# Top-k rounds paced by time budgets and anchored on Vector instructions, query and output splits moved to GpSimd, and output-projection weights loaded ahead in the sparse-attention layer

A Trainium2 kernel in Tile, reviewed for correctness before it was run.

## The reference

~~~python
import math
import jax, jax.numpy as jnp
from jax import lax
import numpy as np
D_MODEL = 1024
BATCH = 1
SEQ = 512
DEPTH = 2
N_MIXERS = 2
N_A = (DEPTH + 1) // 2
N_B = DEPTH // 2
MLA_HEADS = 16
MLA_Q_RANK = 512
MLA_KV_RANK = 256
MLA_NOPE = 64
MLA_ROPE = 32
MLA_V = 64
MLA_IN = MLA_Q_RANK + MLA_KV_RANK + MLA_ROPE
DSA_HEADS = 16
DSA_KV_HEADS = 4
DSA_GROUP = DSA_HEADS // DSA_KV_HEADS
DSA_HEAD_DIM = 64
IDX_HEADS = 8
IDX_DIM = 64
TOPK_MAX = 256
DSA_IN = (DSA_HEADS * DSA_HEAD_DIM + 2 * DSA_KV_HEADS * DSA_HEAD_DIM
          + IDX_HEADS * IDX_DIM + IDX_DIM + IDX_HEADS)
MEM_LEN = 256
XA_HEADS = 4
XA_HEAD_DIM = D_MODEL // XA_HEADS
FFN_HIDDEN = -(-8 * D_MODEL // (3 * 256)) * 256
REL_BUCKETS = 32
REL_MAX_DIST = 128
Q_BLOCK = 128
ROPE_BASE = 10000.0
LN_EPS = 1e-5
RMS_EPS = 1e-6
ALPHA = (2 * DEPTH) ** 0.25
BETA = (8 * DEPTH) ** -0.25
kernel_name = "hybrid_mla_dsa_deepnorm_block"
def layer_norm(x, g, b):
    x32 = x.astype(jnp.float32)
    mu = jnp.mean(x32, axis=-1, keepdims=True)
    var = jnp.mean(jnp.square(x32 - mu), axis=-1, keepdims=True)
    y = (x32 - mu) * lax.rsqrt(var + LN_EPS) * g.astype(jnp.float32) + b.astype(jnp.float32)
    return y.astype(x.dtype)
def rms_norm(x, g):
    x32 = x.astype(jnp.float32)
    y = x32 * lax.rsqrt(jnp.mean(jnp.square(x32), axis=-1, keepdims=True) + RMS_EPS)
    return (y * g.astype(jnp.float32)).astype(x.dtype)
def apply_rope(x, pos):
    r = x.shape[-1]
    inv_freq = ROPE_BASE ** (-jnp.arange(0, r, 2, dtype=jnp.float32) / r)
    ang = pos.astype(jnp.float32)[..., None] * inv_freq
    cos = jnp.cos(ang)[:, :, None, :]
    sin = jnp.sin(ang)[:, :, None, :]
    x32 = x.astype(jnp.float32)
    x1, x2 = x32[..., : r // 2], x32[..., r // 2:]
    out = jnp.concatenate([x1 * cos - x2 * sin, x1 * sin + x2 * cos], axis=-1)
    return out.astype(x.dtype)
def t5_bucket(dist):
    max_exact = REL_BUCKETS // 2
    n = jnp.maximum(dist, 0)
    nf = jnp.maximum(n, 1).astype(jnp.float32)
    large = max_exact + (jnp.log(nf / max_exact) / math.log(REL_MAX_DIST / max_exact)
                         * (REL_BUCKETS - max_exact)).astype(jnp.int32)
    large = jnp.minimum(large, REL_BUCKETS - 1)
    return jnp.where(n < max_exact, n, large)
def to_blocks(a, nb):
    return jnp.moveaxis(a.reshape(a.shape[0], nb, Q_BLOCK, *a.shape[2:]), 1, 0)
def from_blocks(a):
    a = jnp.moveaxis(a, 0, 1)
    return a.reshape(a.shape[0], a.shape[1] * a.shape[2], *a.shape[3:])
gather_rows = jax.vmap(lambda table, idx: table[idx])
def dense_causal_attention(q, k, v, scale):
    s_len = q.shape[1]
    nb = s_len // Q_BLOCK
    key_idx = jnp.arange(s_len)
    def one_block(args):
        q_blk, start = args
        logits = jnp.einsum('bqhd,bkhd->bhqk', q_blk, k).astype(jnp.float32) * scale
        q_idx = start + jnp.arange(Q_BLOCK)
        causal = key_idx[None, :] <= q_idx[:, None]
        logits = jnp.where(causal[None, None], logits, -jnp.inf)
        p = jax.nn.softmax(logits, axis=-1).astype(v.dtype)
        return jnp.einsum('bhqk,bkhd->bqhd', p, v)
    out = lax.map(one_block, (to_blocks(q, nb), jnp.arange(nb) * Q_BLOCK))
    return from_blocks(out)
def mla_mixer(x, pos, w_in, q_norm, w_uq, kv_norm, w_ukv, w_o):
    b, s, _ = x.shape
    h = x @ w_in
    c_q = h[..., :MLA_Q_RANK]
    c_kv = h[..., MLA_Q_RANK:MLA_Q_RANK + MLA_KV_RANK]
    k_rope = h[..., MLA_Q_RANK + MLA_KV_RANK:]
    q = (rms_norm(c_q, q_norm) @ w_uq).reshape(b, s, MLA_HEADS, MLA_NOPE + MLA_ROPE)
    q = jnp.concatenate([q[..., :MLA_NOPE], apply_rope(q[..., MLA_NOPE:], pos)], axis=-1)
    kv = (rms_norm(c_kv, kv_norm) @ w_ukv).reshape(b, s, MLA_HEADS, MLA_NOPE + MLA_V)
    k_nope, v = kv[..., :MLA_NOPE], kv[..., MLA_NOPE:]
    k_rope = apply_rope(k_rope[:, :, None, :], pos)
    k = jnp.concatenate([k_nope, jnp.broadcast_to(k_rope, (b, s, MLA_HEADS, MLA_ROPE))], axis=-1)
    out = dense_causal_attention(q, k, v, (MLA_NOPE + MLA_ROPE) ** -0.5)
    return out.reshape(b, s, MLA_HEADS * MLA_V) @ w_o
def dsa_mixer(x, pos, rel_bias, w_in, w_o):
    b, s, _ = x.shape
    nb = s // Q_BLOCK
    topk = min(TOPK_MAX, s // 4)
    h = x @ w_in
    o1 = DSA_HEADS * DSA_HEAD_DIM
    o2 = o1 + DSA_KV_HEADS * DSA_HEAD_DIM
    o3 = o2 + DSA_KV_HEADS * DSA_HEAD_DIM
    o4 = o3 + IDX_HEADS * IDX_DIM
    o5 = o4 + IDX_DIM
    q = h[..., :o1].reshape(b, s, DSA_HEADS, DSA_HEAD_DIM)
    k = h[..., o1:o2].reshape(b, s, DSA_KV_HEADS, DSA_HEAD_DIM)
    v = h[..., o2:o3].reshape(b, s, DSA_KV_HEADS, DSA_HEAD_DIM)
    q_idx = h[..., o3:o4].reshape(b, s, IDX_HEADS, IDX_DIM)
    k_idx = h[..., o4:o5]
    w_idx = h[..., o5:] * (IDX_HEADS ** -0.5)
    key_idx = jnp.arange(s)
    def one_block(args):
        q_blk, qi_blk, wi_blk, pos_blk, start = args
        t_idx = start + jnp.arange(Q_BLOCK)
        causal = key_idx[None, :] <= t_idx[:, None]
        dots = jnp.einsum('bqhd,bkd->bqhk', qi_blk, k_idx).astype(jnp.float32) * (IDX_DIM ** -0.5)
        score = jnp.einsum('bqh,bqhk->bqk', wi_blk.astype(jnp.float32), jax.nn.relu(dots))
        score = jnp.where(causal[None], score, -jnp.inf)
        _, sel = lax.top_k(score, topk)
        sel_ok = sel <= t_idx[None, :, None]
        k_sel = gather_rows(k, sel)
        v_sel = gather_rows(v, sel)
        pos_sel = gather_rows(pos, sel)
        qg = q_blk.reshape(b, Q_BLOCK, DSA_KV_HEADS, DSA_GROUP, DSA_HEAD_DIM)
        logits = jnp.einsum('bqngd,bqknd->bqngk', qg, k_sel).astype(jnp.float32) * (DSA_HEAD_DIM ** -0.5)
        bucket = t5_bucket(pos_blk[:, :, None] - pos_sel)
        bias = rel_bias[bucket].astype(jnp.float32)
        bias = bias.reshape(b, Q_BLOCK, topk, DSA_KV_HEADS, DSA_GROUP).transpose(0, 1, 3, 4, 2)
        logits = jnp.where(sel_ok[:, :, None, None, :], logits + bias, -jnp.inf)
        p = jax.nn.softmax(logits, axis=-1).astype(v.dtype)
        o = jnp.einsum('bqngk,bqknd->bqngd', p, v_sel)
        return o.reshape(b, Q_BLOCK, DSA_HEADS * DSA_HEAD_DIM)
    out = lax.map(one_block, (to_blocks(q, nb), to_blocks(q_idx, nb), to_blocks(w_idx, nb),
                              to_blocks(pos, nb), jnp.arange(nb) * Q_BLOCK))
    return from_blocks(out) @ w_o
def memory_cross_attention(x, mem, w_q, w_kv, w_o):
    b, s, _ = x.shape
    m = mem.shape[1]
    q = (x @ w_q).reshape(b, s, XA_HEADS, XA_HEAD_DIM)
    kv = (mem @ w_kv).reshape(b, m, 2, XA_HEADS, XA_HEAD_DIM)
    k, v = kv[:, :, 0], kv[:, :, 1]
    logits = jnp.einsum('bshd,bmhd->bhsm', q, k).astype(jnp.float32) * (XA_HEAD_DIM ** -0.5)
    p = jax.nn.softmax(logits, axis=-1).astype(v.dtype)
    o = jnp.einsum('bhsm,bmhd->bshd', p, v)
    return o.reshape(b, s, D_MODEL) @ w_o
def swiglu_ffn(x, w_in, w_down):
    h = x @ w_in
    g, u = h[..., :FFN_HIDDEN], h[..., FFN_HIDDEN:]
    return (jax.nn.silu(g) * u) @ w_down
def setup_inputs(seed: int = 0) -> dict:
    key = jax.random.key(seed)
    ks = jax.random.split(key, 24)
    f32 = jnp.float32
    def w(k, shape, fan_in, scale=1.0):
        return jax.random.normal(k, shape, f32) * (fan_in ** -0.5) * scale
    x = jax.random.normal(ks[0], (BATCH, SEQ, D_MODEL), f32)
    mem = jax.random.normal(ks[1], (BATCH, MEM_LEN, D_MODEL), f32)
    offset = jax.random.randint(ks[2], (BATCH, 1), 0, 1024, dtype=jnp.int32)
    positions = (offset + jnp.arange(SEQ, dtype=jnp.int32)[None, :]).astype(jnp.int32)
    rel_bias = jax.random.normal(ks[3], (REL_BUCKETS, DSA_HEADS), f32) * 0.5
    return {
        "x": x,
        "mem": mem,
        "positions": positions,
        "rel_bias": rel_bias,
        "mla_w_in": w(ks[4], (N_A, D_MODEL, MLA_IN), D_MODEL),
        "mla_q_norm": 1.0 + 0.01 * jax.random.normal(ks[5], (N_A, MLA_Q_RANK), f32),
        "mla_w_uq": w(ks[6], (N_A, MLA_Q_RANK, MLA_HEADS * (MLA_NOPE + MLA_ROPE)), MLA_Q_RANK),
        "mla_kv_norm": 1.0 + 0.01 * jax.random.normal(ks[7], (N_A, MLA_KV_RANK), f32),
        "mla_w_ukv": w(ks[8], (N_A, MLA_KV_RANK, MLA_HEADS * (MLA_NOPE + MLA_V)), MLA_KV_RANK),
        "mla_w_o": w(ks[9], (N_A, MLA_HEADS * MLA_V, D_MODEL), MLA_HEADS * MLA_V, BETA),
        "dsa_w_in": w(ks[10], (N_B, D_MODEL, DSA_IN), D_MODEL),
        "dsa_w_o": w(ks[11], (N_B, DSA_HEADS * DSA_HEAD_DIM, D_MODEL), DSA_HEADS * DSA_HEAD_DIM, BETA),
        "xa_w_q": w(ks[12], (DEPTH, D_MODEL, D_MODEL), D_MODEL),
        "xa_w_kv": w(ks[13], (DEPTH, D_MODEL, 2 * D_MODEL), D_MODEL),
        "xa_w_o": w(ks[14], (DEPTH, D_MODEL, D_MODEL), D_MODEL, BETA),
        "ffn_w_in": w(ks[15], (DEPTH, D_MODEL, 2 * FFN_HIDDEN), D_MODEL),
        "ffn_w_down": w(ks[16], (DEPTH, FFN_HIDDEN, D_MODEL), FFN_HIDDEN, BETA),
        "ln_g": 1.0 + 0.01 * jax.random.normal(ks[17], (DEPTH, 3, D_MODEL), f32),
        "ln_b": 0.01 * jax.random.normal(ks[18], (DEPTH, 3, D_MODEL), f32),
    }
def reference(x, mem, positions, rel_bias, mla_w_in, mla_q_norm, mla_w_uq, mla_kv_norm,
              mla_w_ukv, mla_w_o, dsa_w_in, dsa_w_o, xa_w_q, xa_w_kv, xa_w_o,
              ffn_w_in, ffn_w_down, ln_g, ln_b):
    for i in range(DEPTH):
        j = i // N_MIXERS
        if i % N_MIXERS == 0:
            y = mla_mixer(x, positions, mla_w_in[j], mla_q_norm[j], mla_w_uq[j],
                          mla_kv_norm[j], mla_w_ukv[j], mla_w_o[j])
        else:
            y = dsa_mixer(x, positions, rel_bias, dsa_w_in[j], dsa_w_o[j])
        x = layer_norm(ALPHA * x + y, ln_g[i, 0], ln_b[i, 0])
        y = memory_cross_attention(x, mem, xa_w_q[i], xa_w_kv[i], xa_w_o[i])
        x = layer_norm(ALPHA * x + y, ln_g[i, 1], ln_b[i, 1])
        y = swiglu_ffn(x, ffn_w_in[i], ffn_w_down[i])
        x = layer_norm(ALPHA * x + y, ln_g[i, 2], ln_b[i, 2])
    return x
_drawn_inputs = setup_inputs
def setup_inputs(seed=0):
    import zlib
    import numpy as np
    out = dict(_drawn_inputs(seed))
    spreads = {}
    factors = {'mla_q_norm': 8.0, 'mla_kv_norm': 8.0}
    for name, (base, spread) in spreads.items():
        noise = np.random.default_rng([zlib.crc32(name.encode()), seed]).standard_normal(out[name].shape)
        drawn = base * np.exp(spread * noise) if base else spread * noise
        out[name] = __import__('jax').numpy.asarray(drawn.astype(out[name].dtype))
    for name, factor in factors.items():
        out[name] = (out[name] * factor).astype(out[name].dtype)
    return out
~~~

## The kernel before

This version passed the check below.

Parts that the change does not touch are left out, as marked.

~~~python
import math
from contextlib import ExitStack
import numpy as np
import concourse.bass as bass
import concourse.tile as tile
from concourse import mybir
from concourse.masks import make_identity
from concourse._compat import with_exitstack
F32 = mybir.dt.float32
FR = mybir.dt.float32r
I32 = mybir.dt.int32
AF = mybir.ActivationFunctionType
ALU = mybir.AluOpType
AX = mybir.AxisListType
PSUM = bass.MemoryType.PSUM
DRAM = bass.MemoryType.DRAM
P = 128
S = 512
D = 1024
NT = S // P
NK = D // P
MEM = 256
FFN = 2816
NJ = FFN // P
FFN_GROUPS = ((0, 4), (4, 8), (8, 12), (12, 16), (16, 22))
NG = len(FFN_GROUPS) - 1
FS = FFN_GROUPS[NG][0] * P
ALPHA = 4.0 ** 0.25
LN_EPS = 1e-5
RMS_EPS = 1e-6
BIG = 2.0 ** 100
TOPK = 128
GW = 640
WARM = 8
INV_FREQ = [1.0, 0.5623413324356079, 0.3162277638912201, 0.17782793939113617,
# ... lines 36 to 38 left out
BUCKET_LO = [0, 1, 2, 3, 4, 5, 6, 7, 8, 9, 10, 11, 12, 13, 14, 15, 16, 19, 21, 24, 27, 31, 35, 40,
# ... lines 40 to 57 left out
def tile_hybrid_mla_dsa_deepnorm_block(ctx: ExitStack, tc: tile.TileContext, A: dict, out: bass.AP):
    nc = tc.nc
    cp = ctx.enter_context(tc.tile_pool(name="cp", bufs=1))
    wp = ctx.enter_context(tc.tile_pool(name="wp", bufs=5))
    tp = ctx.enter_context(tc.tile_pool(name="tp", bufs=2))
    pp = ctx.enter_context(tc.tile_pool(name="pp", bufs=4, space=PSUM))
    dp = ctx.enter_context(tc.tile_pool(name="dp", bufs=1, space=DRAM))
# ... lines 65 to 68 left out
    def t2(dt=F32, shape=(P, 512)):
        return tp.tile(list(shape), dt, tag="t2", name=nm("t2"), bufs=39)
    def t8(dt=FR, shape=(P, 4, 512)):
        return tp.tile(list(shape), dt, tag="t8", name=nm("t8"), bufs=9)
    def small(n=1):
        return tp.tile([P, n], F32, tag="sm", name=nm("sm"), bufs=32)
    def bank(tag, shape=(P, 512)):
        return pp.tile(list(shape), F32, tag=tag, name=nm("ps"))
    def split(h, l, src, eng=None):
        nc.scalar.copy(h, src)
        (eng or nc.vector).tensor_tensor(l, src, h.bitcast(F32), op=ALU.subtract)
# ... lines 80 to 83 left out
    def chunk(src, shape, eng=None):
        n = int(np.prod(shape[1:]))
        raw = wp.tile([P, 1024], F32, tag="raw", name=nm("raw"), bufs=3)
        nc.sync.dma_start(raw[:, :n], src)
        h = wp.tile([P, 1024], FR, tag="wh", name=nm("wh"))
        l = wp.tile([P, 1024], FR, tag="wl", name=nm("wl"))
# ... lines 90 to 93 left out
        return (h[:, :n].rearrange("p (k m) -> p k m", k=k), l[:, :n].rearrange("p (k m) -> p k m", k=k))
    def mm3(ps, st, mv, start, stop, more=False):
        nc.tensor.matmul(ps, st[0], mv[0], start=start, stop=False, skip_group_check=more)
        nc.tensor.matmul(ps, st[0], mv[1], start=False, stop=False, skip_group_check=more)
        nc.tensor.matmul(ps, st[1], mv[0], start=False, stop=stop, skip_group_check=more)
    ident = cp.tile([P, P], F32, name="ident")
    make_identity(nc, ident)
    warm = pp.tile([P, 512], F32, tag="b", name="warm")
    for _ in range(WARM):
        nc.tensor.matmul(warm[:, 0:P], ident, ident, start=True, stop=True)
    identr = cp.tile([P, P], FR, name="identr")
    nc.vector.tensor_copy(identr, ident)
    identn = cp.tile([P, P], FR, name="identn")
# ... lines 107 to 111 left out
    cst = cp.tile([P, 8], F32, name="cst")
    mhalf = cp.tile([P, 1], F32, name="mhalf")
    nc.gpsimd.memset(mhalf, -0.5)
    X = [None, None]
    def x_of(tt):
        return X[tt // 2][:, tt % 2]
    def load_x(src):
        for i in range(2):
            X[i] = t8(F32, (P, 2, D))
            nc.sync.dma_start(X[i], src[2 * P * i:2 * P * i + 2 * P, :].rearrange("(t p) d -> p t d", p=P))
    xsp = dp.tile([S, D], F32, name="xsp")
    scr = dp.tile([5, 16, P, GW], F32, name="scr")
    vscr = dp.tile([16, GW], F32, name="vscr")
    flag = cp.tile([1, 1], I32, name="flag")
    ones = cp.tile([P, 1], F32, name="ones")
    nc.gpsimd.memset(ones, 1.0)
    def hi_lo(src, rows, cols):
        res = []
        for op, arg in ((ALU.arith_shift_right, 16), (ALU.bitwise_and, 0xFFFF)):
# ... lines 131 to 137 left out
    raw_w = [wp.tile([P, 4, 256], F32, tag="raw", name=nm("raw"), bufs=3) for _ in range(2)]
# ... lines 139 to 147 left out
    NR, NC = 73, 7
    def general_bias():
# ... lines 150 to 170 left out
        with tc.If(r != 0):
# ... lines 172 to 187 left out
            for qt in range(NT):
                c0 = 127 + 384 - 128 * qt
                for kb in range(qt + 1):
                    ks = slice(P * kb, P * kb + P)
                    g.tensor_scalar(d, kh[:, ks], -1.0, qh[:, qt:qt + 1], op0=ALU.mult, op1=ALU.add)
                    g.tensor_scalar(e, kl[:, ks], -1.0, ql[:, qt:qt + 1], op0=ALU.mult, op1=ALU.add)
                    g.tensor_scalar(d, d, 65536.0, None, op0=ALU.mult)
                    g.tensor_tensor(d, d, e, op=ALU.add)
                    g.memset(ge[0], 1.0)
                    for b in range(32):
                        now, nxt = ge[b % 2], ge[(b + 1) % 2]
                        if b < 31:
                            g.tensor_scalar(nxt, d, float(BUCKET_LO[b + 1]), None, op0=ALU.is_ge)
                            g.tensor_tensor(now, now, nxt, op=ALU.subtract)
                        for c in range(4):
                            dst = acc[c] if b == 0 else tmp
                            g.tensor_tensor(dst, now.unsqueeze(1).broadcast_to((P, 4, P)),
                                            relv[:, b, 4 * c:4 * c + 4].unsqueeze(2).broadcast_to((P, 4, P)), op=ALU.mult)
                            if b:
                                g.tensor_tensor(acc[c], acc[c], tmp, op=ALU.add)
                    for c in range(4):
                        g.dma_start(scr[1 + qt, 4 * c:4 * c + 4, :, c0 + P * kb:c0 + P * kb + P].rearrange("h p k -> p h k"),
                                    acc[c])
        yield
    def bias_table():
# ... lines 213 to 219 left out
        for oh, (lo, hi) in zip(ohs, cols):
            pb = bank("a")
            nc.tensor.matmul(pb[0:16, 0:hi - lo], relb[0:32, 0:16], oh[0:32, 0:hi - lo], start=True, stop=True)
            vb = t2()
            nc.scalar.mul(vb[0:16, 0:hi - lo], pb[0:16, 0:hi - lo], 8.0)
# ... lines 225 to 230 left out
    def rstd_of(var, scale, eps):
        a = small()
        nc.gpsimd.tensor_scalar(a, var, scale, eps, op0=ALU.mult, op1=ALU.add)
        b = small()
        nc.gpsimd.tensor_tensor(b, a, mhalf, op=ALU.pow)
        return b
    def k_of(tiles, k):
        h, l = tiles[k // 4]
        return h[:, k % 4], l[:, k % 4]
    def load_ln(i, j):
        gb = t8(F32, (P, 2, D))
        nc.sync.dma_start(gb[:, 0], A["ln_g"][i, j:j + 1].broadcast_to((P, D)))
        nc.sync.dma_start(gb[:, 1], A["ln_b"][i, j:j + 1].broadcast_to((P, D)))
        return gb
    LASTS = (((0, 512), (512, 1024)), ((0, 704), (704, 1024)))
    TAIL = ((0, 256), (256, 512))
    class Norm:
        def __init__(self, gb, last=False, spill=False):
            self.gb, self.last, self.spill = gb, last, spill
            self.stats = {}
            self.XT = None if last else [(t8(), t8()) for _ in range(2)]
        def stat(self, tt, n, c0=0, c1=512):
            if tt not in self.stats:
# ... lines 254 to 258 left out
        def finish(self, tt):
            mv = small(2)
            nc.vector.bn_aggr(mv, self.stats[tt][:, 0:6 * self.ns[tt]].rearrange("p (a b) -> p a b", b=6))
            rs = rstd_of(mv[:, 1:2], 1.0, LN_EPS)
            if self.last:
                for (c0, c1), eng in zip(LASTS[tt == NT - 1], (nc.vector, nc.gpsimd)):
                    sl = slice(c0, c1)
                    nc.vector.scalar_tensor_tensor(x_of(tt)[:, sl], x_of(tt)[:, sl], mv[:, 0:1], self.gb[:, 0, sl],
                                                   op0=ALU.subtract, op1=ALU.mult)
                for (c0, c1), eng in zip(LASTS[tt == NT - 1], (nc.vector, nc.gpsimd)):
                    sl = slice(c0, c1)
                    if eng is nc.vector:
                        eng.scalar_tensor_tensor(x_of(tt)[:, sl], x_of(tt)[:, sl], rs, self.gb[:, 1, sl],
                                                 op0=ALU.mult, op1=ALU.add)
                    else:
                        nc.scalar.mul(x_of(tt)[:, sl], x_of(tt)[:, sl], rs)
                        eng.tensor_tensor(x_of(tt)[:, sl], x_of(tt)[:, sl], self.gb[:, 1, sl], op=ALU.add)
                    nc.sync.dma_start(out[P * tt:P * tt + P, sl], x_of(tt)[:, sl])
                return
            for n in range(2):
                sl = slice(512 * n, 512 * n + 512)
                nc.vector.scalar_tensor_tensor(x_of(tt)[:, sl], x_of(tt)[:, sl], mv[:, 0:1], self.gb[:, 0, sl],
                                               op0=ALU.subtract, op1=ALU.mult)
                nc.vector.scalar_tensor_tensor(x_of(tt)[:, sl], x_of(tt)[:, sl], rs, self.gb[:, 1, sl],
                                               op0=ALU.mult, op1=ALU.add)
                pt = bank("b", (P, 4, P))
                for k in range(4):
                    nc.tensor.transpose(pt[:, k], x_of(tt)[:, 512 * n + P * k:512 * n + P * k + P], ident)
                h, l = self.XT[n]
                split(h[:, :, P * tt:P * tt + P], l[:, :, P * tt:P * tt + P], pt)
            if self.spill:
                nc.sync.dma_start(xsp[P * tt:P * tt + P, :], x_of(tt))
    def residual(ps, tt, n, first, c0=0, c1=512):
        x = x_of(tt)[:, 512 * n + c0:512 * n + c1]
        ps = ps[:, c0:c1]
        if first:
            nc.vector.scalar_tensor_tensor(x, x, ALPHA, ps, op0=ALU.mult, op1=ALU.add)
        else:
            nc.vector.tensor_tensor(x, x, ps, op=ALU.add)
    def out_proj(src, w, kc, norm, first):
        nk = 2 * kc
        for n in range(2):
            ws = [chunk(w(n, c), (P, 2, 512)) for c in range(kc)] if n else None
            if n == 0:
                ps = [bank("b") for _ in range(NT)]
                for c in range(kc):
                    wh, wl = chunk(w(n, c), (P, 2, 512))
                    for i in range(2):
                        k = 2 * c + i
                        sh, sl = src(k)
                        for tt in range(NT):
                            ts_ = slice(P * tt, P * tt + P)
                            mm3(ps[tt], (sh[:, ts_], sl[:, ts_]), (wh[:, i], wl[:, i]), k == 0, k == nk - 1)
                for tt in range(NT):
                    residual(ps[tt], tt, n, first)
                    if norm:
                        norm.stat(tt, n)
            else:
                for tt in range(NT):
                    ts_ = slice(P * tt, P * tt + P)
                    parts = TAIL if norm.last and tt == NT - 1 else ((0, 512),)
                    for c0, c1 in parts:
                        p1 = bank("b")
                        for k in range(nk):
                            sh, sl = src(k)
                            wh, wl = ws[k // 2]
                            mm3(p1[:, c0:c1], (sh[:, ts_], sl[:, ts_]), (wh[:, k % 2, c0:c1], wl[:, k % 2, c0:c1]), k == 0, k == nk - 1)
                        if tt and c0 == 0:
                            norm.finish(tt - 1)
                        residual(p1, tt, n, first, c0, c1)
                        norm.stat(tt, n, c0, c1)
                norm.finish(NT - 1)
    HALVES = ((0, 256), (256, 512))
    def proj(ps, w, XT, cols):
        for k in range(NK):
            xh, xl = k_of(XT, k)
            mm3(ps[:, cols[0]:cols[1]], (w[0][:, k], w[1][:, k]),
                (xh[:, cols[0]:cols[1]], xl[:, cols[0]:cols[1]]), k == 0, k == NK - 1)
    def proj_tiles(ws, XT, halves):
        pss = [bank("a") for _ in ws]
        if halves:
            for cols in HALVES:
                for ps, w in zip(pss, ws):
                    proj(ps, w, XT, cols)
        else:
            for ps, w in zip(pss, ws):
                proj(ps, w, XT, (0, 512))
        return pss
    class Softmax:
        def __init__(self, parts):
            self.parts = parts
            self.nb, self.sm = small(4), small(4)
        def exp(self, i, src, scale, in1=None):
            Sx, nb = self.parts[i], self.nb[:, i:i + 1]
            if in1 is not None:
                nc.vector.tensor_tensor_reduce(out=Sx, in0=src, in1=in1, op0=ALU.add, op1=ALU.min,
                                               scale=-scale, scalar=3e38, accum_out=nb)
                src, scale = Sx, -1.0
            else:
                nc.vector.tensor_reduce(nb, src, axis=AX.X, op=ALU.max)
                nc.vector.tensor_scalar(nb, nb, -scale, None, op0=ALU.mult)
            nc.scalar.activation(Sx, src, AF.Exp, bias=nb, scale=scale, accum_out=self.sm[:, i:i + 1])
        def bcast(self, dst):
            rc = small(4)
            nc.vector.reciprocal(rc, self.sm)
            nc.gpsimd.tensor_copy(dst, rc.unsqueeze(2).broadcast_to((P, 4, 64)))
            return self.parts
        def normalise(self):
            rc = small(4)
            nc.vector.reciprocal(rc, self.sm)
            for i, Sx in enumerate(self.parts):
                nc.vector.tensor_scalar(Sx, Sx, rc[:, i:i + 1], None, op0=ALU.mult)
            return self.parts
    def ts_of(tt):
        return slice(P * tt, P * tt + P)
    XT = [(t8(), t8()) for _ in range(2)]
    ckv8 = t8()
    ckv = (ckv8[:, 0:2], ckv8[:, 2:4])
    cq = (t8(), t8())
    def trig():
        posf, ang, kk = t2(), t2(), t2()
        nc.vector.tensor_copy(posf, posi)
        nc.vector.tensor_scalar(ang, posf, cst[:, 0:1], None, op0=ALU.mult)
        two_pi = 2 * math.pi
        pieces = []
        rest = two_pi
        for _ in range(2):
            e = math.frexp(rest)[1]
            q = math.ldexp(math.floor(math.ldexp(rest, 11 - e)), e - 11)
            pieces.append(q)
            rest -= q
        pieces.append(rest)
        MAGIC = 1.5 * 2.0 ** 23
        for sh in (20, 10, 0):
            s = 2.0 ** sh
            if sh:
                nc.vector.tensor_scalar(kk, ang, 1.0 / (two_pi * s), MAGIC, op0=ALU.mult, op1=ALU.add)
            else:
                nc.vector.tensor_scalar(kk, ang, 1.0 / two_pi, cst[:, 1:2], op0=ALU.mult, op1=ALU.add)
                nc.vector.tensor_scalar(kk, kk, MAGIC, None, op0=ALU.add)
            nc.vector.tensor_scalar(kk, kk, MAGIC, None, op0=ALU.subtract)
            for q in pieces:
                nc.vector.scalar_tensor_tensor(ang, kk, -q * s, ang, op0=ALU.mult, op1=ALU.add)
            yield
        nc.vector.tensor_scalar(ang, ang, cst[:, 2:3], math.pi, op0=ALU.add, op1=ALU.min)
        nc.vector.tensor_scalar(ang, ang, -math.pi, None, op0=ALU.max)
        nc.scalar.activation(TK, ang, AF.Sin)
        nc.vector.tensor_copy(T0[64:96], TK[0:32])
        nc.scalar.copy(T0[96:128], TK[64:96])
        nc.vector.tensor_copy(T1[0:32], TK[0:32])
        nc.scalar.copy(T1[32:64], TK[64:96])
        yield
    TK, T0, T1 = t2(), t2(), t2()
    nc.gpsimd.memset(T0[0:64], 1.0)
    nc.gpsimd.memset(T1[64:128], 1.0)
    ps2 = [bank("b") for _ in range(NT)]
    for c in range(4):
        h, l = XT[c // 2]
        rx, rw = raw_x[c // 2], raw_w[c // 2]
        if c % 2 == 0:
            wh = wp.tile([P, 4, 256], FR, tag="wh", name=nm("wh"))
            wl = wp.tile([P, 4, 256], FR, tag="wl", name=nm("wl"))
# ... lines 421 to 456 left out
    MSC = 96.0 ** -0.5
    wts = {}
    V = {}
    OF = {}
# ... lines 461 to 528 left out
    def mla_scores(h, q):
# ... lines 530 to 533 left out
        for qt in range(NT):
            n = P * (qt + 1)
            N = max(n, 256)
# ... lines 537 to 541 left out
    def mla_t(h, sx):
# ... lines 543 to 547 left out
        PT = []
# ... lines 549 to 560 left out
        return PT
    def mla_pv(h, PT):
        pr, e = h // 2, h % 2
        of, rb = OF[pr]
# ... lines 565 to 591 left out
    for h in range(16):
        PT = mla_t(h, Ss.pop(h))
# ... lines 594 to 606 left out
    def load_mem():
        m = []
        for c in range(2):
            raw = wp.tile([P, 4, 256], F32, tag="raw", name=nm("raw"), bufs=3)
# ... lines 611 to 634 left out
    def cross(i, XT, m, kv0):
        OT = []
        kvs = {0: kv0}
        def q_proj(hd):
            ws = [chunk(A["xa_q"][i, 2 * hd + dt], (P, NK, P)) for dt in range(2)]
            pq = proj_tiles(ws, XT, hd == 0)
            Q = []
# ... lines 642 to 657 left out
        def pv(hd, sx):
            Ss = sx.normalise()
            Vt = kvs[hd][1]
            PT = []
# ... lines 662 to 676 left out
        Q = q_proj(0)
        for hd in range(4):
            Ss = scores(hd, Q)
            if hd < 3:
                Q = q_proj(hd + 1)
# ... lines 682 to 684 left out
    def sp_operands(e, o):
# ... lines 686 to 693 left out
        g.tensor_tensor(s34[:, lo], e[:, lo], e[:, hi], op=ALU.subtract)
        g.tensor_tensor(s34[:, hi], o[:, lo], s12[:, hi], op=ALU.subtract)
        s12h, s12l, s34h, s34l = t2(FR), t2(FR), t2(FR), t2(FR)
        split(s12h, s12l, s12)
        split(s34h, s34l, s34)
        return {"A11": (a11[:, lo], a11[:, hi]), "A12": (oh[:, lo], ol[:, lo]), "A22": (oh[:, hi], ol[:, hi]),
                "S1": (s12h[:, lo], s12l[:, lo]), "S2": (s12h[:, hi], s12l[:, hi]),
                "S3": (s34h[:, lo], s34l[:, lo]), "S4": (s34h[:, hi], s34l[:, hi])}
    def sp_weights(src):
        r1, r2, r3 = t8(F32), t8(F32), t8(F32)
        nc.sync.dma_start(r1, src[:, 0:4])
        nc.sync.dma_start(r2, src[:, 4:8])
        def half(r, i):
            return r[:, 2 * i:2 * i + 2].rearrange("p a b -> p (a b)")
        B11, B12, B22, B21, T2, T3 = half(r1, 0), half(r1, 1), half(r2, 0), half(r2, 1), half(r3, 0), half(r3, 1)
        g = nc.gpsimd
        g.tensor_tensor(T3, B22, B12, op=ALU.subtract)
        g.tensor_tensor(B12, B12, B11, op=ALU.subtract)
        g.tensor_tensor(T2, B22, B12, op=ALU.subtract)
        return {"B11": B11, "T1": B12, "B22": B22, "B21": B21, "T2": T2, "T3": T3}
    def sp_steps(pairs, W, touched):
        c1, c2 = [bank("b"), bank("b")], [bank("b"), bank("b")]
        def radd(ps, tt, n):
            x = x_of(tt)[:, 512 * n:512 * n + 512]
            if (tt, n) in touched:
                nc.vector.tensor_tensor(x, x, ps, op=ALU.add)
            else:
                nc.vector.scalar_tensor_tensor(x, x, ALPHA, ps, op0=ALU.mult, op1=ALU.add)
                touched.add((tt, n))
        prods = (("A11", "B11", c1, True, (0, 0)), ("A12", "B21", c2, True, (0, 0)),
                 ("S2", "T2", c1, False, (0, 1)), ("S1", "T1", c2, True, (2, 1)),
                 ("S4", "B22", c2, False, (0, 1)), ("S3", "T3", c1, False, (2, 1)),
                 ("A22", "T4", c1, False, (2, 0)))
        for op, wn, ps, start, (t0, n) in prods:
            h = wp.tile([P, 1024], FR, tag="wh", name=nm("wh"))
            l = wp.tile([P, 1024], FR, tag="wl", name=nm("wl"))
            split(h, l, W[wn])
            if wn == "B21":
                nc.gpsimd.tensor_tensor(W["B21"], W["B21"], W["T2"], op=ALU.subtract)
                W["T4"] = W["B21"]
            yield
            for t in range(2):
                ts_ = slice(P * t, P * t + P)
                for i, pr in enumerate(pairs):
                    cs = slice(512 * i, 512 * i + 512)
                    mm3(ps[t], (pr[op][0][:, ts_], pr[op][1][:, ts_]), (h[:, cs], l[:, cs]),
                        start and i == 0, i == len(pairs) - 1, not start)
                radd(ps[t], t0 + t, n)
            yield
    def ffn(i, XT, norm_of, between=None):
# ... lines 744 to 750 left out
        H = []
        for gi, (j0, j1) in enumerate(FFN_GROUPS):
            last = gi == len(FFN_GROUPS) - 1
            if between:
                next(between, None)
            pairs = []
            if not last:
                W = sp_weights(A["ffn_dg"][i, gi])
            for j in range(j0, j1, 2):
                if j == 0:
                    pss = proj_tiles([chunk(A["ffn_in"][i, jj, gu], (P, NK, P)) for jj in (j, j + 1) for gu in range(2)],
                                     XT, True)
                    eo = [gate(pss[2 * jj], pss[2 * jj + 1]) for jj in range(2)]
                else:
                    eo = []
                    for jj in (j, j + 1):
                        pgu = []
                        for gu in range(2):
                            w = chunk(A["ffn_in"][i, jj, gu], (P, NK, P))
                            next(steps, None)
                            ps = bank("a")
                            proj(ps, w, XT, (0, 512))
                            next(steps, None)
                            pgu.append(ps)
                        eo.append(gate(*pgu))
                if last:
                    for sg in eo:
                        hh = (t2(FR), t2(FR))
                        split(hh[0], hh[1], sg)
                        H.append(hh)
                else:
                    pairs.append(sp_operands(*eo))
            if not last:
                steps = sp_steps(pairs, W, touched)
        norm = norm_of()
        out_proj(lambda k: H[k], lambda n, c: A["ffn_dl"][i, n, c], len(H) // 2, norm, False)
        return norm
    mem = load_mem()
    norm = Norm(load_ln(0, 0))
    out_proj(lambda k: OTs[k], lambda n, c: A["mla_o"][n, c], 4, norm, True)
    kv0 = xa_kv(0, 0, mem)
    OT = cross(0, norm.XT, mem, kv0)
    norm = Norm(load_ln(0, 1))
    out_proj(lambda k: OT[k], lambda n, c: A["xa_o"][0, n, c], 4, norm, True)
    norm = ffn(0, norm.XT, lambda: Norm(load_ln(0, 2), spill=True), general_bias())
    r = nc.values_load(flag[0:1, 0:1], engines=(mybir.EngineType.SP,), min_val=0, max_val=1)
    XT = norm.XT
    def stack_q(ps, QA, QB):
        nc.scalar.copy(QA[0:64], ps[0:64])
        nc.scalar.copy(QB[64:128], ps[64:128])
        nc.vector.tensor_tensor(QA[64:128], ps[0:64], QA[0:64].bitcast(F32), op=ALU.subtract)
        nc.vector.tensor_tensor(QB[0:64], ps[64:128], QB[64:128].bitcast(F32), op=ALU.subtract)
    wvs = [chunk(A["w_vi"][:, 264 * k0:264 * k1], (P, k1 - k0, 264)) for k0, k1 in ((0, 3), (3, 6), (6, 8))]
    VD = t8(FR, (P, 4, 4, P))
    wi = cp.tile([P, NT, 8], F32, name="wi")
    for tt in range(NT):
        pv = bank("a")
        ts_ = slice(P * tt, P * tt + P)
        for k in range(NK):
            xh, xl = k_of(XT, k)
            w = wvs[k // 3]
            mm3(pv[:, 0:264], (xh[:, ts_], xl[:, ts_]), (w[0][:, k % 3], w[1][:, k % 3]), k == 0, k == NK - 1)
        pv4 = pv[:, 0:256].rearrange("p (g d) -> p g d", g=4)
        split(VD[:, tt, :, 0:64], VD[:, tt, :, 64:128], pv4)
        nc.vector.tensor_scalar(wi[:, tt], pv[:, 256:264], 8.0 ** -0.5, None, op0=ALU.mult)
    (pk,) = proj_tiles([chunk(A["w_ki"], (P, NK, P))], XT, False)
    KIA, KIB = t2(FR), t2(FR)
    split(KIA, KIB, pk)
    masks = [None] + [t2() for _ in range(1, NT)]
    for j in range(4):
        (pq,) = proj_tiles([chunk(A["w_qi"][j], (P, NK, P))], XT, False)
        qi = (t2(FR), t2(FR))
        stack_q(pq, qi[0], qi[1])
        for qt in range(1, NT):
            n = P * (qt + 1)
            ts_ = slice(P * qt, P * qt + P)
            acc = masks[qt]
            for e in range(2):
                h = 2 * j + e
                ps = bank("b")
                nc.tensor.matmul(ps[:, :n], qi[e][:, ts_], KIA[:, :n], start=True, stop=False)
                nc.tensor.matmul(ps[:, :n], qi[e][:, ts_], KIB[:, :n], start=False, stop=True)
                rl = t2()
                nc.scalar.activation(rl[:, :n], ps[:, :n], AF.Relu, scale=0.125)
                if h == 0:
                    nc.vector.tensor_scalar(acc[:, :n], rl[:, :n], wi[:, qt, 0:1], None, op0=ALU.mult)
                else:
                    nc.vector.scalar_tensor_tensor(acc[:, :n], rl[:, :n], wi[:, qt, h:h + 1], acc[:, :n],
                                                   op0=ALU.mult, op1=ALU.add)
            if j == 3:
                nc.gpsimd.affine_select(out=acc[:, n - P:n], in_=acc[:, n - P:n], pattern=[[-1, P]],
                                        compare_op=ALU.is_ge, fill=-1e30, base=0, channel_multiplier=1)
    mk0f = t2()
    nc.gpsimd.memset(mk0f[:, 0:256], 0.0)
    nc.gpsimd.affine_select(out=mk0f[:, 0:256], in_=mk0f[:, 0:256], pattern=[[-1, 256]],
                            compare_op=ALU.is_ge, fill=-BIG, base=0, channel_multiplier=1)
    MK = t8()
    nc.vector.tensor_copy(MK[:, 0, 0:256], mk0f[:, 0:256])
    masks[0] = MK[:, 0]
    NTK, NTI = 4, 2
    KA, KB = [], []
    for j in range(2):
        (pk,) = proj_tiles([chunk(A["w_k"][j], (P, NK, P), nc.gpsimd)], XT, False)
        kt_ = t8()
        for e in range(2):
            ka, kb = kt_[:, 2 * e], kt_[:, 2 * e + 1]
            src = pk[64 * e:64 * e + 64]
            nc.scalar.copy(ka[64 * e:64 * e + 64], src)
            nc.scalar.copy(ka[64 - 64 * e:128 - 64 * e], src)
            ref = ka[64 * e:64 * e + 64].bitcast(F32)
            nc.vector.tensor_tensor(kb[64 * e:64 * e + 64], src, ref, op=ALU.subtract)
            nc.scalar.copy(kb[64 - 64 * e:128 - 64 * e], kb[64 * e:64 * e + 64].bitcast(F32))
            KA.append(ka)
            KB.append(kb)
    def topk(qt, its):
        n = P * (qt + 1)
        acc = masks[qt]
        for it in its:
            m8 = tp.tile([P, 8], F32, tag="m8", name=nm("m8"), bufs=4)
            nc.vector.max(out=m8, in_=acc[:, :n])
            nc.vector.match_replace(out=acc[:, :n], in_to_replace=m8, in_values=acc[:, :n], imm_value=-3e38)
        if its[-1] < TOPK // 8 - 1:
            return
        mk = MK[:, qt]
        nc.vector.tensor_scalar(mk[:, :n], acc[:, :n], -2e38, -BIG, op0=ALU.is_gt, op1=ALU.mult)
        masks[qt] = mk
    todo = [(qt, [i]) for qt in range(1, NT) for i in range(TOPK // 8)]
    Q = []
    for j in range(8):
        for _ in range(NTK):
            topk(*todo.pop(0))
        (pq,) = proj_tiles([chunk(A["w_q"][j], (P, NK, P), nc.gpsimd)], XT, False)
        if j < 4:
            if j % 2 == 0:
                qt8 = t8()
            qa, qb = qt8[:, 2 * (j % 2)], qt8[:, 2 * (j % 2) + 1]
        else:
            qa, qb = t2(FR), t2(FR)
        stack_q(pq, qa, qb)
        Q += [qa, qb]
    OTd = [(t2(FR), t2(FR)) for _ in range(NK)]
    def dsa_scores(qt, g):
        n = P * (qt + 1)
        N = max(n, 256)
        ts_ = slice(P * qt, P * qt + P)
        c0 = 127 + 384 - 128 * qt
        bt = t8(F32, (P, 4, 512))
        nc.sync.dma_start(bt[:, :, 0:n],
                          scr[bass.ds(r * (1 + qt), 1), 4 * g:4 * g + 4, :, c0:c0 + n].rearrange("a h p k -> p (a h) k"))
        sx = Softmax([bt[:, i, 0:n] for i in range(4)])
        for i in range(4):
            ps = bank("b")
            nc.tensor.matmul(ps[:, :N], identr, masks[qt][:, :N], start=True, stop=False)
            nc.tensor.matmul(ps[:, :N], Q[4 * g + i][:, ts_], KA[g][:, :N], start=False, stop=False)
            nc.tensor.matmul(ps[:, :N], Q[4 * g + i][:, ts_], KB[g][:, :N], start=False, stop=True)
            sx.exp(i, ps[:, :n], 0.125, bt[:, i, 0:n])
        return sx
    def dsa_t(qt, g, sx):
        rb = t2(F32, (P, 4, 64))
        Ss = sx.bcast(rb)
        PT = []
        for kb in range(qt + 1):
            pt = bank("a")
            for i in range(4):
                if qt < 2:
                    nc.tensor.matmul(pt[:, P * i:P * i + P], Ss[i][:, P * kb:P * kb + P], ident, start=(i == 0), stop=(i == 3))
                else:
                    nc.tensor.transpose(pt[:, P * i:P * i + P], Ss[i][:, P * kb:P * kb + P], ident)
            Ph, Pl = t2(FR), t2(FR)
            (split_pe if qt < 2 else split)(Ph, Pl, pt)
            PT.append((Ph, Pl))
        return rb, PT
    def dsa_pv(qt, g, rb, PT):
        ts_ = slice(P * qt, P * qt + P)
        po = bank("a")
        for kb in range(qt + 1):
            nc.tensor.matmul(po, VD[:, kb, g], PT[kb][0], start=(kb == 0), stop=False)
            nc.tensor.matmul(po, VD[:, kb, g], PT[kb][1], start=False, stop=(kb == qt))
        tmp = t2()
        nc.scalar.copy(tmp[0:64], po[64:128])
        OF = t2(F32, (P, 2, P))
        ov = po[0:64].rearrange("p (i j q) -> p i j q", j=2, q=P)
        tv = tmp[0:64].rearrange("p (i j q) -> p i j q", j=2, q=P)
        for e in range(2):
            nc.vector.tensor_tensor(OF[64 * e:64 * e + 64], ov[:, :, e], tv[:, :, e], op=ALU.add)
        pr_ = bank("a", (P, 2, P))
        for i in range(2):
            nc.tensor.transpose(pr_[:, i], rb[:, 2 * i:2 * i + 2].rearrange("p a b -> p (a b)"), ident)
        nc.vector.tensor_tensor(OF, OF, pr_, op=ALU.mult)
        for i in range(2):
            oh_, ol_ = OTd[2 * g + i]
            split(oh_[:, ts_], ol_[:, ts_], OF[:, i])
    items = [(qt, g) for qt in range(NT) for g in range(4)]
    LA = 12
    Ss, PT = {}, {}
    def run_s(i):
        if i < 16:
            Ss[i] = dsa_scores(*items[i])
    def run_t(i):
        PT[i] = dsa_t(*items[i], Ss.pop(i))
    run_s(0)
    run_s(1)
    run_t(0)
    for i in range(16):
        a = 1 if i < LA else 0
        if i != LA:
            run_s(i + 1 + a)
            run_t(i + a)
        dsa_pv(*items[i], *PT.pop(i))
        for _ in range(NTI):
            if todo:
                topk(*todo.pop(0))
    load_x(xsp)
    mem = load_mem()
    norm = Norm(load_ln(1, 0))
    out_proj(lambda k: OTd[k], lambda n, c: A["dsa_o"][n, c], 4, norm, True)
    kv0 = xa_kv(1, 0, mem)
    OT = cross(1, norm.XT, mem, kv0)
    norm = Norm(load_ln(1, 1))
    out_proj(lambda k: OT[k], lambda n, c: A["xa_o"][1, n, c], 4, norm, True)
    ffn(1, norm.XT, lambda: Norm(load_ln(1, 2), last=True))
def _fm(w):
    k, m = w.shape
    return w.reshape(k // P, P, m // P, P).transpose(2, 1, 0, 3).reshape(m // P, P, k)
def _tm(w, kk, n):
    k, m = w.shape
    return w.reshape(k // (P * kk), kk, P, m // n, n).transpose(3, 0, 2, 1, 4).reshape(m // n, k // (P * kk), P, kk * n)
def _quarters(w):
    w = w.reshape(NG, 2, 2, P, 2, 512)
    q = [w[:, :, a, :, b].transpose(0, 2, 1, 3) for a, b in ((0, 0), (0, 1), (1, 1), (1, 0))]
    return np.concatenate(q, 2)
def layout(inputs):
    I = {k: np.asarray(v) for k, v in inputs.items()}
    f = {}
    x = I["x"][0]
    f["x"] = x
    f["xT"] = x.T.reshape(4, 2, P, S).transpose(0, 2, 1, 3).reshape(4, P, 1024)
    f["memT"] = I["mem"][0].T.reshape(2, 4, P, MEM).transpose(0, 2, 1, 3).reshape(2, P, 1024)
    f["positions"] = I["positions"]
    f["rel_bias"] = I["rel_bias"]
# ... lines 991 to 998 left out
    for h in range(16):
        nope, rope = uq[:, h, :64], uq[:, h, 64:]
        rs = [rope, rope[:, 16:], rope[:, :16]]
        cols += [nope] + rs if h % 2 == 0 else rs + [nope]
    uq = np.concatenate(cols, 1)
    f["w_uq"] = uq.reshape(4, P, 8, 256).transpose(2, 1, 0, 3).reshape(8, P, 1024)
# ... lines 1005 to 1011 left out
    f["w_q"] = _fm(w[:, :1024])
    f["w_k"] = _fm(w[:, 1024:1280])
    f["w_vi"] = np.concatenate([w[:, 1280:1536], w[:, 2112:2120]], 1).reshape(8, P, 264).transpose(1, 0, 2).reshape(P, 8 * 264)
    f["w_qi"] = _fm(w[:, 1536:2048])
    f["w_ki"] = _fm(np.concatenate([w[:, 2048:2112], w[:, 2048:2112]], 1))[0]
    f["dsa_o"] = _tm(I["dsa_w_o"][0], 2, 512)
    f["xa_q"] = np.stack([_fm(I["xa_w_q"][i]) for i in range(2)])
    f["xa_k"] = np.stack([_fm(I["xa_w_kv"][i][:, :1024]) for i in range(2)])
# ... lines 1020 to 1026 left out
    f["consts"], f["onehot"] = _constants()
    return {k: np.ascontiguousarray(v) for k, v in f.items()}
def kernel(**inputs):
    import concourse.bacc as _bacc
    from concourse.bass_utils import run_bass_kernel_spmd as _run
    f = layout(inputs)
    nc = _bacc.Bacc("TRN2", target_bir_lowering=False, num_devices=1)
    arrays = {f"in_{k}_dram": v for k, v in f.items()}
    A = {k: nc.dram_tensor(f"in_{k}_dram", v.shape, mybir.dt.from_np(v.dtype), kind="ExternalInput").ap()
         for k, v in f.items()}
    out = nc.dram_tensor("out_0_dram", (S, D), F32, kind="ExternalOutput").ap()
    with tile.TileContext(nc) as tc:
        tile_hybrid_mla_dsa_deepnorm_block(tc, A, out)
    r = _run(nc, [arrays], core_ids=[0])
    return r.results[0]["out_0_dram"].reshape(1, S, D)
~~~

## The change

The change rebalances the engines in the sparse-attention layer. Top-k rounds start during the K projections, are handed out by a time budget per step, and are queued behind a chosen Vector instruction with `tc.issue_after` so that they do not delay the PSUM evacuations. Part of the query split and the hi/lo split of early attention outputs move to GpSimd. The first four weight chunks of the output projection are loaded and split during items 8 to 11, so `out_proj` can begin at once.

~~~diff
--- before.py
+++ after.py
@@ -294,16 +294,16 @@
         if first:
             nc.vector.scalar_tensor_tensor(x, x, ALPHA, ps, op0=ALU.mult, op1=ALU.add)
         else:
             nc.vector.tensor_tensor(x, x, ps, op=ALU.add)
-    def out_proj(src, w, kc, norm, first):
+    def out_proj(src, w, kc, norm, first, ready=()):
         nk = 2 * kc
         for n in range(2):
             ws = [chunk(w(n, c), (P, 2, 512)) for c in range(kc)] if n else None
             if n == 0:
                 ps = [bank("b") for _ in range(NT)]
                 for c in range(kc):
-                    wh, wl = chunk(w(n, c), (P, 2, 512))
+                    wh, wl = ready[c] if ready else chunk(w(n, c), (P, 2, 512))
                     for i in range(2):
                         k = 2 * c + i
                         sh, sl = src(k)
                         for tt in range(NT):
@@ -799,8 +799,16 @@
         nc.scalar.copy(QA[0:64], ps[0:64])
         nc.scalar.copy(QB[64:128], ps[64:128])
         nc.vector.tensor_tensor(QA[64:128], ps[0:64], QA[0:64].bitcast(F32), op=ALU.subtract)
         nc.vector.tensor_tensor(QB[0:64], ps[64:128], QB[64:128].bitcast(F32), op=ALU.subtract)
+    def stack_q_both(ps, QA, QB):
+        f = t2()
+        nc.scalar.copy(QB[64:128], ps[64:128])
+        low = nc.vector.tensor_tensor(QB[0:64], ps[64:128], QB[64:128].bitcast(F32), op=ALU.subtract)
+        nc.scalar.copy(QA[0:64], ps[0:64])
+        nc.scalar.copy(f[0:64], ps[0:64])
+        nc.gpsimd.tensor_tensor(QA[64:128], f[0:64], QA[0:64].bitcast(F32), op=ALU.subtract)
+        return low
     wvs = [chunk(A["w_vi"][:, 264 * k0:264 * k1], (P, k1 - k0, 264)) for k0, k1 in ((0, 3), (3, 6), (6, 8))]
     VD = t8(FR, (P, 4, 4, P))
     wi = cp.tile([P, NT, 8], F32, name="wi")
     for tt in range(NT):
@@ -846,23 +854,8 @@
                             compare_op=ALU.is_ge, fill=-BIG, base=0, channel_multiplier=1)
     MK = t8()
     nc.vector.tensor_copy(MK[:, 0, 0:256], mk0f[:, 0:256])
     masks[0] = MK[:, 0]
-    NTK, NTI = 4, 2
-    KA, KB = [], []
-    for j in range(2):
-        (pk,) = proj_tiles([chunk(A["w_k"][j], (P, NK, P), nc.gpsimd)], XT, False)
-        kt_ = t8()
-        for e in range(2):
-            ka, kb = kt_[:, 2 * e], kt_[:, 2 * e + 1]
-            src = pk[64 * e:64 * e + 64]
-            nc.scalar.copy(ka[64 * e:64 * e + 64], src)
-            nc.scalar.copy(ka[64 - 64 * e:128 - 64 * e], src)
-            ref = ka[64 * e:64 * e + 64].bitcast(F32)
-            nc.vector.tensor_tensor(kb[64 * e:64 * e + 64], src, ref, op=ALU.subtract)
-            nc.scalar.copy(kb[64 - 64 * e:128 - 64 * e], kb[64 * e:64 * e + 64].bitcast(F32))
-            KA.append(ka)
-            KB.append(kb)
     def topk(qt, its):
         n = P * (qt + 1)
         acc = masks[qt]
         for it in its:
@@ -874,20 +867,40 @@
         mk = MK[:, qt]
         nc.vector.tensor_scalar(mk[:, :n], acc[:, :n], -2e38, -BIG, op0=ALU.is_gt, op1=ALU.mult)
         masks[qt] = mk
     todo = [(qt, [i]) for qt in range(1, NT) for i in range(TOPK // 8)]
+    def rounds(us, anchor=None):
+        with tc.issue_after(anchor.ins) if anchor else ExitStack():
+            while todo and us > 0:
+                us -= (0.85, 1.19, 1.45)[todo[0][0] - 1]
+                topk(*todo.pop(0))
+    KA, KB = [], []
+    low = None
+    for j in range(2):
+        rounds(2.5, low)
+        (pk,) = proj_tiles([chunk(A["w_k"][j], (P, NK, P), nc.gpsimd)], XT, False)
+        kt_ = t8()
+        for e in range(2):
+            ka, kb = kt_[:, 2 * e], kt_[:, 2 * e + 1]
+            src = pk[64 * e:64 * e + 64]
+            nc.scalar.copy(ka[64 * e:64 * e + 64], src)
+            nc.scalar.copy(ka[64 - 64 * e:128 - 64 * e], src)
+            ref = ka[64 * e:64 * e + 64].bitcast(F32)
+            low = nc.vector.tensor_tensor(kb[64 * e:64 * e + 64], src, ref, op=ALU.subtract)
+            nc.scalar.copy(kb[64 - 64 * e:128 - 64 * e], kb[64 * e:64 * e + 64].bitcast(F32))
+            KA.append(ka)
+            KB.append(kb)
     Q = []
     for j in range(8):
-        for _ in range(NTK):
-            topk(*todo.pop(0))
+        rounds(4.2, low)
         (pq,) = proj_tiles([chunk(A["w_q"][j], (P, NK, P), nc.gpsimd)], XT, False)
         if j < 4:
             if j % 2 == 0:
                 qt8 = t8()
             qa, qb = qt8[:, 2 * (j % 2)], qt8[:, 2 * (j % 2) + 1]
         else:
             qa, qb = t2(FR), t2(FR)
-        stack_q(pq, qa, qb)
+        low = stack_q_both(pq, qa, qb)
         Q += [qa, qb]
     OTd = [(t2(FR), t2(FR)) for _ in range(NK)]
     def dsa_scores(qt, g):
         n = P * (qt + 1)
@@ -926,45 +939,52 @@
         for kb in range(qt + 1):
             nc.tensor.matmul(po, VD[:, kb, g], PT[kb][0], start=(kb == 0), stop=False)
             nc.tensor.matmul(po, VD[:, kb, g], PT[kb][1], start=False, stop=(kb == qt))
         tmp = t2()
-        nc.scalar.copy(tmp[0:64], po[64:128])
+        last = nc.scalar.copy(tmp[0:64], po[64:128])
         OF = t2(F32, (P, 2, P))
         ov = po[0:64].rearrange("p (i j q) -> p i j q", j=2, q=P)
         tv = tmp[0:64].rearrange("p (i j q) -> p i j q", j=2, q=P)
         for e in range(2):
-            nc.vector.tensor_tensor(OF[64 * e:64 * e + 64], ov[:, :, e], tv[:, :, e], op=ALU.add)
+            add = nc.vector.tensor_tensor(OF[64 * e:64 * e + 64], ov[:, :, e], tv[:, :, e], op=ALU.add)
         pr_ = bank("a", (P, 2, P))
         for i in range(2):
             nc.tensor.transpose(pr_[:, i], rb[:, 2 * i:2 * i + 2].rearrange("p a b -> p (a b)"), ident)
         nc.vector.tensor_tensor(OF, OF, pr_, op=ALU.mult)
         for i in range(2):
             oh_, ol_ = OTd[2 * g + i]
-            split(oh_[:, ts_], ol_[:, ts_], OF[:, i])
+            if qt < 3:
+                nc.gpsimd.tensor_copy(oh_[:, ts_], OF[:, i])
+                nc.gpsimd.tensor_tensor(ol_[:, ts_], OF[:, i], oh_[:, ts_].bitcast(F32), op=ALU.subtract)
+            else:
+                split(oh_[:, ts_], ol_[:, ts_], OF[:, i])
+        return last, add
     items = [(qt, g) for qt in range(NT) for g in range(4)]
     LA = 12
     Ss, PT = {}, {}
     def run_s(i):
         if i < 16:
             Ss[i] = dsa_scores(*items[i])
     def run_t(i):
         PT[i] = dsa_t(*items[i], Ss.pop(i))
+    wo = []
     run_s(0)
     run_s(1)
     run_t(0)
     for i in range(16):
         a = 1 if i < LA else 0
         if i != LA:
             run_s(i + 1 + a)
             run_t(i + a)
-        dsa_pv(*items[i], *PT.pop(i))
-        for _ in range(NTI):
-            if todo:
-                topk(*todo.pop(0))
+        last, add = dsa_pv(*items[i], *PT.pop(i))
+        rounds(3.0, add)
+        if 7 < i < 12:
+            with tc.issue_after(last.ins):
+                wo.append(chunk(A["dsa_o"][0, i - 8], (P, 2, 512), nc.gpsimd))
     load_x(xsp)
     mem = load_mem()
     norm = Norm(load_ln(1, 0))
-    out_proj(lambda k: OTd[k], lambda n, c: A["dsa_o"][n, c], 4, norm, True)
+    out_proj(lambda k: OTd[k], lambda n, c: A["dsa_o"][n, c], 4, norm, True, wo)
     kv0 = xa_kv(1, 0, mem)
     OT = cross(1, norm.XT, mem, kv0)
     norm = Norm(load_ln(1, 1))
     out_proj(lambda k: OT[k], lambda n, c: A["xa_o"][1, n, c], 4, norm, True)
~~~

## The check

The check is the build for the chip, then a run in the instruction-level simulator with its race detector on. The run must end, and the outputs must be finite and agree with the reference within bounds. The ways it can end:

A. it passes
B. a data race: two accesses to the same memory (SBUF, PSUM or DRAM) that nothing orders, a PSUM bank conflict among them
C. a semaphore race: a wait that different increments can meet, or an increment or clear that is not ordered with a wait and can change what the wait sees
D. deadlock or hang: instructions wait on each other for ever, whether the build finds the cycle, the simulator stops, or the run times out
E. NaN or inf turns up in an output or on the way
F. wrong values: finite, but they differ from the reference by more than the check allows
G. a read of memory that was never written or still holds another tile's data, or an access out of bounds
H. the build refuses the kernel: no space, an operand or instruction that the hardware rules do not allow, or a check of the builder such as low-precision accumulation
I. the chip stops the program with an error

## The review, before the run

**Top-k order against its readers.** `dsa_scores` reads `masks[qt]` when the code is traced, so all 16 rounds of a tile must be traced before its first use.
- K loop, `rounds(2.5, low)`: 0.85 per round gives 3 rounds, twice, so 6.
- Q loop, `rounds(4.2, low)`: j=0 and j=1 take 5 each, which ends qt=1 at exactly 16. j=2..5 take 4 each (1.19), which ends qt=2. j=6 and j=7 take 3 each (1.45), so 6 rounds of qt=3 are done.
- Item loop, `rounds(3.0, add)`: 3, 3, 3, 1, so `todo` is empty at i=3.
- Item 4 (qt=1) is traced at i=2, item 8 at i=6 and item 12 at i=10. Every mask is final by then.

**Slots of `t8` (9).** This is the tightest place. At j=2 the live tiles are XT (4), `VD`, `MK`, two `kt_` and the first `qt8`, nine in all. The second `qt8` must wait until XT is released, after the projection of j=7.
- The earlier version has the same shape and builds, because later ready work can run meanwhile.
- pq(2) and pq(3) hold two of the four "a" banks. j=4..7 rotate through the other two and write `t2` tiles.
- New edges: the rounds of j=3 now wait for `low` of j=2, and so are stuck until XT is free. No projection, weight chunk or `low` depends on a round, so XT is still released.
- The new `f` tiles of j=2 and j=3 come before j=4's `t2` tiles in tag order. `nc.scalar.copy(f[0:64], ps[0:64])` needs only pq, so it does not block them. No cycle.

**Slots of `t2` (39).** Each `f` lives only until its GpSimd subtract. In the item loop Q holds 8 and `OTd` 16. At i=11, 7 for PT[11] plus 9 for PT[12] would make 40. The last `Pl` waits for the `po` matmuls of item 11, which have a free "a" bank. This is as before, and `masks[3]` now ends sooner in trace order.

**Slots of `wh`/`wl` (5) and `raw` (3).** `wo` holds four of five. No visible code needs another before `out_proj`. Its n=1 chunks take the fifth and then those freed by n=0's matmuls. The fourth `raw` waits for the first split, which waits only for `last` of item 8. The part of `load_mem` left out cannot hold `wh` through the projection: two held there plus the four of `ws` would already have exceeded five before.

**Anchors.** Every `issue_after` edge points to an instruction traced earlier on the same engine: `low` and `add` on Vector, `last` on Scalar. The edges carry no data, and tile tracking still supplies the semaphores. `low` is None only for the first call, which takes `ExitStack()`.

**`stack_q_both`.** QA receives hi and lo of rows 0..63, and QB lo and hi of rows 64..127, the same layout as `stack_q`. GpSimd reads `f` and never PSUM, which the Trainium skill's PSUM page requires. Both its inputs start at partition 0. Only `f[0:64]` is written and read. The output starts at partition 64, a move between halves that the visible GpSimd code did not make before. Scalar now reads `ps[0:64]` while Vector may read `ps[64:128]`: different quadrants.

**Output split on GpSimd.** `tensor_copy` writes `oh_` as float32r and the subtract reads it back on the same partitions. GpSimd very probably wrote float32r already, through `chunk(..., nc.gpsimd)`. Rounding should match the Scalar copy. Any residue goes to `ol_`.

**`ready`.** `A["dsa_o"][0, i - 8]` for i=8..11 is c=0..3 with the same `(P, 2, 512)` view. Other callers pass nothing.

**Least trust:** `nc.gpsimd.tensor_tensor(QA[64:128], f[0:64], ...)`, for its partition move, and the nearby wait of the second `qt8`.

Chances: A 83%, B 2%, C 1%, D 5%, E 1%, F 3%, G 1%, H 4%, I 0%.
Forecast: A.

## The result

The version deadlocked.

~~~text
DeadlockException: Deadlock detected!
Tile t8_1582_11109 (needed by I-11111, InstTensorCopy from kernel.py::805) is waiting for a slot of tag 't8' of pool 'tp' (bufs=9); all of that tag's slots are held by t8_1386_10062, t8_1387_10063, t8_1388_10064, t8_1389_10065, t8_1449_10402, t8_1536_10860, t8_1544_10902, t8_1552_10951, t8_1562_11006.
Tile raw_1926_12353 (needed by I-12354, InstDMACopy from kernel.py::87) is waiting for a slot of tag 'raw' of pool 'wp' (bufs=3); all of that tag's slots are held by raw_1848_12089, raw_1873_12174, raw_1898_12259.
Tile ps_1621_11283 (needed by I-11284, InstMatmult from kernel.py::96) is waiting for a slot of tag 'a' of pool 'pp' (bufs=4); all of that tag's slots are held by ps_1581_11084, ps_1591_11134, ps_1600_11183, ps_1611_11235.
Tile ps_1661_11412 (needed by I-11413, InstMatmult from kernel.py::916) is waiting for a slot of tag 'b' of pool 'pp' (bufs=4); all of that tag's slots are held by ps_1654_11384, ps_1655_11390, ps_1656_11396, ps_1657_11402.
If the tiles on a line above must be live at the same time, raise bufs= for their tag or give some of them another tag.
  line 1058, in kernel: with tile.TileContext(nc) as tc:
~~~

## The repair

A later version passed the same check. Against the failing version:

~~~diff
--- before.py
+++ after.py
@@ -796,22 +796,22 @@
     r = nc.values_load(flag[0:1, 0:1], engines=(mybir.EngineType.SP,), min_val=0, max_val=1)
     XT = norm.XT
     def stack_q(ps, QA, QB):
         nc.scalar.copy(QA[0:64], ps[0:64])
         nc.scalar.copy(QB[64:128], ps[64:128])
         nc.vector.tensor_tensor(QA[64:128], ps[0:64], QA[0:64].bitcast(F32), op=ALU.subtract)
         nc.vector.tensor_tensor(QB[0:64], ps[64:128], QB[64:128].bitcast(F32), op=ALU.subtract)
     def stack_q_both(ps, QA, QB):
         f = t2()
+        nc.scalar.copy(f[0:64], ps[0:64])
         nc.scalar.copy(QB[64:128], ps[64:128])
         low = nc.vector.tensor_tensor(QB[0:64], ps[64:128], QB[64:128].bitcast(F32), op=ALU.subtract)
         nc.scalar.copy(QA[0:64], ps[0:64])
-        nc.scalar.copy(f[0:64], ps[0:64])
         nc.gpsimd.tensor_tensor(QA[64:128], f[0:64], QA[0:64].bitcast(F32), op=ALU.subtract)
         return low
     wvs = [chunk(A["w_vi"][:, 264 * k0:264 * k1], (P, k1 - k0, 264)) for k0, k1 in ((0, 3), (3, 6), (6, 8))]
     VD = t8(FR, (P, 4, 4, P))
     wi = cp.tile([P, NT, 8], F32, name="wi")
     for tt in range(NT):
         pv = bank("a")
         ts_ = slice(P * tt, P * tt + P)
         for k in range(NK):
~~~

## Which parts matter

Each of these was run through the same check:

- only the part of the repair at lines 805 to 805 (from `nc.scalar.copy(QB[64:128], ps[64:128])`) of the failing version: passed the check
- only the part of the repair at lines 808 to 808 (from `nc.scalar.copy(f[0:64], ps[0:64])`) of the failing version: was refused by the build ("  line 1057, in kernel: with tile.TileContext(nc) as tc:")

## Why

The fault lies in where `stack_q_both` first writes `f`. `f` has tag `t2`, and its only write, `nc.scalar.copy(f[0:64], ps[0:64])`, stands last of the four instructions that read `ps`. The three before it are `nc.scalar.copy(QB[64:128], ps[64:128])`, the Vector subtract into `QB[0:64]`, and `nc.scalar.copy(QA[0:64], ps[0:64])`. For j = 2 and j = 3 these three write the second `qt8`, which has tag `t8`.

**The holders of `t8`.** At j = 2 the nine slots hold XT (four), `VD`, `MK`, two `kt_` and the first `qt8`. The message lists nine holders, and the waiter `t8_1582` is stopped at line 805, the first write of the second `qt8`. XT was written earlier in the code and is released only after the projection of j = 7.

**Which trips are stuck.** Names count up by one per tile. From `ps_1581`, pq of j = 2, the names run `qt8` 1582, `f` 1583, four `m8`, three chunk tiles, then `ps_1591` for j = 3. The same counting gives `ps_1600` for j = 4, `ps_1611` for j = 5 and `ps_1621` for j = 6. So pq(2) to pq(5) hold all four "a" banks and pq(6) waits.

**The cycle.**
1. The copy into `f` of j = 2 is kept behind the stuck reads of the same `ps`.
2. For j = 4 and later, `qa` and `qb` also have tag `t2`. Tiles of one tag are first written in code order, so they come after `f` of j = 2 and j = 3.
3. pq(4) and pq(5) are therefore not evacuated, and pq(6) gets no bank.
4. The last projections never run, XT stays, and the second `qt8` gets no slot.

No line names `t2`. That fits a wait for order in that tag, not a shortage of its 39 slots. The old `stack_q` wrote no `t2` tile at j = 2 and j = 3, so j = 4 to 7 could pass the stuck trips and free XT. This also shows that Scalar and Vector work may pass a blocked instruction of another trip.

**The other lines of the message follow from this.** `ps_1654` to `ps_1657` are the banks of the first `dsa_scores`. Their `exp` writes `bt`, a `t8` tile that comes after the second `qt8` in tag order. `ps_1661` is the first bank of the next `dsa_scores`. The `raw` line comes from `chunk` at line 87 and fits the early `wo` loads: three hold their slots while their splits wait behind `last`. Those tiles were not counted out to trips.

**The repair.** It makes the copy into `f` the first reader of `ps`. `f` then takes its slot as soon as the projection ends, and `t2` moves on to j = 4. pq(2) and pq(3) still hold two banks, but j = 4 to 7 rotate through the other two and release XT. The wait on `t8` remains; only its knot with `t2` is gone. It breaks the cycle without changing a slot count.

The runs of parts decide. Adding the early copy alone, with the late one kept, passed, so the first write of `f` is what matters. Deleting the late copy alone was refused by the build. That leaves `f` read and never written, which is the likely reason, but the printed line does not say so. With the early copy in place, the deletion only removes a duplicate.

**Not settled.** No run prints the edge that held the late copy. The likeliest is that accesses to one PSUM bank within a tile are kept in order, so that the Scalar copy waits for the Vector subtract. The time budgets, the anchors and `ready` are unchanged in the version that passed.

## On a chip

Nothing would reach a chip, because the deadlock is raised while the build assigns slots (`with tile.TileContext(nc) as tc:`). This rests on the tool's message; no page or run shows what a program with this order would do on the hardware.

## The review in hindsight

The review had nearly every piece: the nine `t8` tiles, the release of XT after j = 7, pq(2) and pq(3) holding two banks, and the new `f` tiles standing before j = 4's tiles in tag order. It then closed the suspicion with "`nc.scalar.copy(f[0:64], ps[0:64])` needs only pq, so it does not block them. No cycle."

That step looked only at the data the copy reads. It did not ask whether the copy may run ahead of three earlier reads of the same bank, all stuck on the `t8` tile. A related line, "different quadrants", was right that the two reads do not collide on the hardware, but it does not settle order, since the framework may order by whole bank. The code order in `stack_q_both` showed the risk: the only first write of a `t2` tile stood behind writes to a `t8` tile already known to be waiting.

It named "the nearby wait of the second `qt8`" among the places of least trust, yet gave D only 5%.

## What to carry to other kernels

When a helper gains a scratch tile, find its first write and ask what stands before it in the same call. If an earlier instruction there waits for a slot of another tag, the scratch tile can hold back every later tile of its own tag, even with slots free. Put the scratch tile's first write ahead of the writes that may wait, as the passing run did. Do not count a read of a PSUM tile as free to run early merely because its data is ready: earlier reads of the same tile may hold it back.
